# A change to a kernel

A Trainium2 kernel in Tile. Each change is traced through the code before it is run; then its result is given, and at the end why.

## The inputs

From the reference program:

~~~python
D_MODEL = 1024
BATCH = 1
SEQ = 256
DEPTH = 2
HEAD_DIM = 64
ROT_DIM = HEAD_DIM // 4
ROPE_THETA = 500000.0
DIFF_HEADS = 4
DIFF_VDIM = 2 * HEAD_DIM
SB_HEADS = 8
MOBA_HEADS = 8
MOBA_BLOCK = 256
MOBA_TOPK = 3
MOBA_Q_CHUNK = 64
Q_BLOCK = 128
FFN_DIM = 2816
NORM_EPS = 1e-6
DIFF_QK_W = DIFF_HEADS * 2 * HEAD_DIM
DIFF_W = DIFF_HEADS * DIFF_VDIM
SB_W = SB_HEADS * HEAD_DIM
MOBA_W = MOBA_HEADS * HEAD_DIM
IN_SIZES = (DIFF_QK_W, DIFF_QK_W, DIFF_W, SB_W, SB_W, SB_W, MOBA_W, MOBA_W, MOBA_W, D_MODEL, D_MODEL, D_MODEL)
IN_W = 3 * (DIFF_QK_W + DIFF_QK_W // 2) + 3 * SB_W + 3 * MOBA_W - 3 * (DIFF_QK_W // 2) + 3 * D_MODEL - 3 * DIFF_QK_W + DIFF_QK_W * 2 + DIFF_W
kernel_name = "hybrid_diff_stickbreak_moba_macaron"
_drawn_inputs = setup_inputs
def setup_inputs(seed: int = 0) -> dict:
    key = jax.random.key(seed)
    ks = jax.random.split(key, 24)
    f32 = jnp.float32
    def nrm(k, shape, fan_in):
        return jax.random.normal(k, shape, f32) * (fan_in ** -0.5)
    def gain(k, shape):
        return 1.0 + 0.02 * jax.random.normal(k, shape, f32)
    L, D = DEPTH, D_MODEL
    return {
        "x": jax.random.normal(ks[0], (BATCH, SEQ, D), f32),
        "w_in": nrm(ks[1], (L, D, IN_W), D),
        "w_diff_o": nrm(ks[2], (L, DIFF_W, D), DIFF_W),
        "w_sb_o": nrm(ks[3], (L, SB_W, D), SB_W),
        "w_moba_o": nrm(ks[4], (L, MOBA_W, D), MOBA_W),
        "w_out": nrm(ks[5], (L, D, D), D),
        "lam_q1": 0.1 * jax.random.normal(ks[6], (L, HEAD_DIM), f32),
        "lam_k1": 0.1 * jax.random.normal(ks[7], (L, HEAD_DIM), f32),
        "lam_q2": 0.1 * jax.random.normal(ks[8], (L, HEAD_DIM), f32),
        "lam_k2": 0.1 * jax.random.normal(ks[9], (L, HEAD_DIM), f32),
        "diff_norm_g": gain(ks[10], (L, DIFF_VDIM)),
        "ffn1_wg": nrm(ks[11], (L, D, FFN_DIM), D),
        "ffn1_wu": nrm(ks[12], (L, D, FFN_DIM), D),
        "ffn1_wd": nrm(ks[13], (L, FFN_DIM, D), FFN_DIM),
        "ffn2_wg": nrm(ks[14], (L, D, FFN_DIM), D),
        "ffn2_wu": nrm(ks[15], (L, D, FFN_DIM), D),
        "ffn2_wd": nrm(ks[16], (L, FFN_DIM, D), FFN_DIM),
        "g_ffn1_pre": gain(ks[17], (L, D)),
        "g_ffn1_post": gain(ks[18], (L, D)),
        "g_mix_pre": gain(ks[19], (L, D)),
        "g_mix_post": gain(ks[20], (L, D)),
        "g_ffn2_pre": gain(ks[21], (L, D)),
        "g_ffn2_post": gain(ks[22], (L, D)),
    }
def setup_inputs(seed=0):
    import zlib
    import numpy as np
    out = dict(_drawn_inputs(seed))
    spreads = {}
    factors = {'lam_q2': 3.227,
     'diff_norm_g': 3.524,
     'g_ffn1_post': 3.798,
     'g_mix_post': 2.82,
     'g_ffn2_pre': 4.358,
     'g_ffn2_post': 18.982}
    for name, (base, spread) in spreads.items():
        noise = np.random.default_rng([zlib.crc32(name.encode()), seed]).standard_normal(out[name].shape)
        drawn = base * np.exp(spread * noise) if base else spread * noise
        out[name] = __import__('jax').numpy.asarray(drawn.astype(out[name].dtype))
    for name, factor in factors.items():
        out[name] = (out[name] * factor).astype(out[name].dtype)
    return out
~~~

## The kernel

This version passes the check below.

~~~python
import math
from contextlib import ExitStack
import concourse.bass as bass
import concourse.tile as tile
from concourse import mybir
from concourse._compat import with_exitstack
F32 = mybir.dt.float32
F32R = mybir.dt.float32r
BF16 = mybir.dt.bfloat16
AF = mybir.ActivationFunctionType
ALU = mybir.AluOpType
AX = mybir.AxisListType
PSUM = bass.MemoryType.PSUM
P = 128
D = 1024
KD = D // P
SEQ = 256
NT = SEQ // P
L = 2
FF = 2816
FC = 256
NFC = FF // FC
HEADS = 8
HD = 64
ROT = 16
EPS = 1e-6
BIG = 1.0e30
BLK = 2048
FFN_BLKS = 3 * NFC
IN_CHUNKS = 15
MIX_BLKS = 2 * IN_CHUNKS + 6 + 4
LAYER_BLKS = 2 * FFN_BLKS + MIX_BLKS
LAG = 4
AHEAD = 2
W_BUFS = 6
RAW_BUFS = 2
C_ID, C_MS, C_MZ, C_TRI, C_ONE, C_ROPE = 0, 128, 256, 384, 512, 640
C_W = C_ROPE + NT * 2 * ROT
class Stream:
    def __init__(self, nc, wall, raw, wp):
        self.nc, self.wall, self.raw, self.wp = nc, wall, raw, wp
        self.ready = {}
        self.n = 0
    def upto(self, j):
        nc = self.nc
        while self.n < min(j, L * LAYER_BLKS):
            i = self.n
            w = self.raw.tile([P, BLK], F32, tag="raw", name=f"raw{i}")
            nc.sync.dma_start(w, self.wall[i])
            hi = self.wp.tile([P, BLK], F32R, tag="whi", name=f"whi{i}")
            lo = self.wp.tile([P, BLK], F32R, tag="wlo", name=f"wlo{i}")
            nc.scalar.activation(hi, w, AF.Copy)
            nc.vector.tensor_sub(lo, w, hi.bitcast(F32))
            self.ready[i] = (hi, lo)
            self.n += 1
    def get(self, j):
        self.upto(j + 1)
        return self.ready[j]
@with_exitstack
def trunk(ctx: ExitStack, tc, x, wall, gpre, gpost, lamv, dgain, cst, out):
    nc = tc.nc
    cp = ctx.enter_context(tc.tile_pool(name="const", bufs=1))
    raw = ctx.enter_context(tc.tile_pool(name="raw", bufs=RAW_BUFS))
    wp = ctx.enter_context(tc.tile_pool(name="w", bufs=W_BUFS))
    sp = ctx.enter_context(tc.tile_pool(name="act", bufs=2))
    ps = ctx.enter_context(tc.tile_pool(name="ps", bufs=2, space=PSUM))
    xs = []
    for t in range(NT):
        xt = cp.tile([P, D], F32, tag=f"x{t}", name=f"x{t}")
        nc.scalar.dma_start(xt, x[t * P:(t + 1) * P, :])
        xs.append(xt)
    cs = sp.tile([P, C_W], F32, tag="t4", name="cs", bufs=4)
    nc.scalar.dma_start(cs, cst)
    lv = sp.tile([P, L, 4, HD], F32, tag="t4", name="lv", bufs=4)
    nc.scalar.dma_start(lv, bass.AP(tensor=lamv.tensor, offset=lamv.offset,
                                    ap=[[0, P], [1, L * 4 * HD]]))
    dg = cp.tile([P, L], F32, tag="dg", name="dg")
    nc.scalar.dma_start(dg, dgain)
    w = Stream(nc, wall, raw, wp)
    w.upto(AHEAD)
    ident = cp.tile([P, P], F32, tag="ident", name="ident")
    nc.vector.tensor_copy(ident, cs[:, C_ID:C_ID + P])
    rope_t = cp.tile([P, NT * 2 * ROT], F32, tag="rope", name="rope_t")
    nc.vector.tensor_copy(rope_t, cs[:, C_ROPE:C_W])
    rope = rope_t.rearrange("p (t k r) -> p t k r", t=NT, k=2)
    ident_b = cp.tile([P, P], BF16, tag="identb", name="ident_b")
    nc.vector.tensor_copy(ident_b, ident)
    mask_s = cp.tile([P, 4, P], BF16, tag="masks", name="mask_s")
    mask_z = cp.tile([P, 4, P], BF16, tag="maskz", name="mask_z")
    for m, c in ((mask_s, C_MS), (mask_z, C_MZ)):
        nc.vector.tensor_copy(m, cs[:, None, c:c + P].to_broadcast([P, 4, P]))
    tri = cp.tile([P, 2, P], F32R, tag="tri", name="tri")
    nc.vector.tensor_copy(tri, cs[:, C_TRI:C_TRI + 2 * P].rearrange("p (a b) -> p a b", a=2))
    lam = cp.tile([P, L], F32, tag="lam", name="lam")
    lprod = sp.tile([P, L, 2, HD], F32, tag="t4", name="lprod", bufs=4)
    lsum = cp.tile([P, L, 2], F32, tag="lsum", name="lsum")
    nc.vector.tensor_mul(lprod, lv[:, :, 0:4:2, :], lv[:, :, 1:4:2, :])
    nc.vector.tensor_reduce(lsum, lprod, axis=AX.X, op=ALU.add)
    nc.scalar.activation(lsum, lsum, AF.Exp)
    linit = [0.8 - 0.6 * math.exp(-0.3 * l) for l in range(L)]
    for l in range(L):
        nc.vector.scalar_tensor_tensor(lam[:, l:l + 1], lsum[:, l, 0:1], linit[l], lsum[:, l, 1:2],
                                       op0=ALU.add, op1=ALU.subtract)
        nc.vector.tensor_scalar(dg[:, l:l + 1], dg[:, l:l + 1], 1.0 - linit[l], None, op0=ALU.mult)
    nhalf = cp.tile([P, 4], F32, tag="nhalf", name="nhalf")
    nc.gpsimd.memset(nhalf, -0.5)
    gains = {}
    def gain(kind, i):
        if (kind, i) not in gains:
            src = gpre if kind == "pre" else gpost
            g = sp.tile([P, D], F32, tag="gain", name=f"g{kind}{i}", bufs=2)
            nc.sync.dma_start(g, bass.AP(tensor=src.tensor, offset=src.offset + i * D,
                                         ap=[[0, P], [1, D]]))
            gains[kind, i] = g
        return gains[kind, i]
    def rstd_of(ssq, n, k, scale, name):
        r = sp.tile([P, k], F32, tag="rstd", name=name, bufs=4)
        nc.gpsimd.tensor_scalar(r, ssq, scale ** -2 / n, EPS * scale ** -2, op0=ALU.mult, op1=ALU.add)
        nc.gpsimd.tensor_tensor(r, r, nhalf[:, :k], op=ALU.pow)
        return r
    def sumsq(src, n, name):
        junk = sp.tile([P, n], F32, tag="t4", name=name + "j", bufs=4)
        s = sp.tile([P, 1], F32, tag="ssq", name=name + "s", bufs=4)
        nc.scalar.activation(junk, src, AF.Square, accum_out=s)
        return s
    def split_T(src, nk, name, tag, bufs):
        hi = sp.tile([P, nk, P], F32R, tag=tag + "h", name=name + "h", bufs=bufs)
        lo = sp.tile([P, nk, P], F32R, tag=tag + "l", name=name + "l", bufs=bufs)
        for a in range(0, nk, 4):
            n = min(4, nk - a)
            pt = ps.tile([P, 4, P], F32, tag="tr", name=f"{name}p{a}")
            for k in range(n):
                nc.tensor.transpose(pt[:, k, :], src[:, (a + k) * P:(a + k + 1) * P], ident)
            nc.scalar.activation(hi[:, a:a + n], pt[:, :n], AF.Copy)
            nc.vector.tensor_sub(lo[:, a:a + n], pt[:, :n], hi[:, a:a + n].bitcast(F32))
        return hi, lo
    def prenorm(t, i, name):
        ssq = sumsq(xs[t], D, name)
        r = rstd_of(ssq, D, 1, 1.0, name + "r")
        xn = sp.tile([P, D], F32, tag="t4", name=name + "n", bufs=4)
        nc.vector.scalar_tensor_tensor(xn, xs[t], r, gain("pre", i), op0=ALU.mult, op1=ALU.mult)
        return split_T(xn, KD, name + "T", "xT", NT)
    def postnorm(t, acc, i, scale, name):
        ssq = sumsq(acc, D, name)
        r = rstd_of(ssq, D, 1, scale, name + "r")
        y = sp.tile([P, D], F32, tag="t4", name=name + "y", bufs=4)
        nc.vector.scalar_tensor_tensor(y, acc, r, gain("post", i), op0=ALU.mult, op1=ALU.mult)
        nc.vector.tensor_add(xs[t], xs[t], y)
    def mm3(o, xT, k, wblk, kk, width, first, last):
        xh, xl = xT
        wh, wl = (b.rearrange("p (k n) -> p k n", n=width) for b in wblk)
        banks = range(0, width, 512)
        for n in banks:
            nc.tensor.matmul(o[:, n:n + 512], xh[:, k, :], wh[:, kk, n:n + 512],
                             start=first, stop=False)
            nc.tensor.matmul(o[:, n:n + 512], xh[:, k, :], wl[:, kk, n:n + 512],
                             start=False, stop=False)
        for n in banks:
            nc.tensor.matmul(o[:, n:n + 512], xl[:, k, :], wh[:, kk, n:n + 512],
                             start=False, stop=last)
    def proj(o, xT, j, nhb):
        for hb in range(nhb):
            wb = w.get(j + hb)
            for kk in range(4):
                mm3(o, xT, 4 * hb + kk, wb, kk, 512, hb == 0 and kk == 0,
                    hb == nhb - 1 and kk == 3)
            yield
    def wide(acc, xT, k0, j, first, last):
        wb = w.get(j)
        for kk in range(2):
            mm3(acc, xT, k0 + kk, wb, kk, D, first and kk == 0, last and kk == 1)
    def ffn(t, l, which, j):
        nm = f"f{l}{which}{t}"
        xT = prenorm(t, 3 * l + (0 if which == 0 else 2), nm)
        acc = ps.tile([P, D], F32, tag="acc", name=nm + "acc")
        hs = {}
        def down(c):
            wide(acc, hs.pop(c), 0, jd[c], c == 0, c == NFC - 1)
        ju, jd, n = {}, {}, j
        for c in range(NFC):
            ju[c] = n
            n += 2
            if c:
                jd[c - 1] = n
                n += 1
        jd[NFC - 1] = n
        for c in range(NFC):
            gu = ps.tile([P, 512], F32, tag="gu", name=f"{nm}gu{c}")
            yield from proj(gu, xT, ju[c], 2)
            s = sp.tile([P, FC], F32, tag="tok", name=f"{nm}s{c}", bufs=4)
            nc.scalar.activation(s, gu[:, :FC], AF.Silu)
            h = sp.tile([P, FC], F32, tag="tok", name=f"{nm}h{c}", bufs=4)
            nc.vector.tensor_mul(h, s, gu[:, FC:])
            hs[c] = split_T(h, FC // P, f"{nm}hT{c}", "mT", 4)
            if c:
                down(c - 1)
                yield
        down(NFC - 1)
        yield
        postnorm(t, acc, 3 * l + (0 if which == 0 else 2), 0.5, nm + "o")
    kT, vS = {}, {}
    def rotate(src, t, name):
        s = src.rearrange("p (h d) -> p h d", d=HD)
        cc = rope[:, t, 0, None, :].to_broadcast([P, HEADS, ROT])
        sn = rope[:, t, 1, :]
        h = ROT // 2
        a = sp.tile([P, HEADS, ROT], F32, tag="rot", name=name + "ra", bufs=4)
        b = sp.tile([P, HEADS, ROT], F32, tag="rot", name=name + "rb", bufs=4)
        nc.vector.tensor_mul(a, s[:, :, :ROT], cc)
        nc.vector.tensor_mul(b[:, :, :h], s[:, :, h:ROT], sn[:, None, :h].to_broadcast([P, HEADS, h]))
        nc.vector.tensor_mul(b[:, :, h:], s[:, :, :h], sn[:, None, h:].to_broadcast([P, HEADS, h]))
        nc.vector.tensor_add(s[:, :, :ROT], a, b)
    def heads_T(o, t, scale, rot, name, tag, bufs):
        tok = sp.tile([P, 512], F32, tag="tok", name=name + "tok", bufs=4)
        nc.scalar.activation(tok, o, AF.Copy, scale=scale)
        if rot:
            rotate(tok, t, name)
        pt = ps.tile([P, 4, P], F32, tag="tr", name=name + "p")
        for k in range(4):
            nc.tensor.transpose(pt[:, k, :], tok[:, k * P:(k + 1) * P], ident)
        r = sp.tile([P, 4, P], F32, tag=tag, name=name, bufs=bufs)
        nc.scalar.activation(r, pt, AF.Copy)
        return r
    def head(a, h):
        return a[(h % 2) * HD:(h % 2 + 1) * HD, h // 2, :]
    def split(src, name, tag, bufs, scale=1.0):
        hi = sp.tile([P, 4, P], F32R, tag=tag + "h", name=name + "h", bufs=bufs)
        lo = sp.tile([P, 4, P], F32R, tag=tag + "l", name=name + "l", bufs=bufs)
        nc.scalar.activation(hi, src, AF.Copy, scale=scale)
        if isinstance(scale, float):
            nc.vector.tensor_sub(lo, src, hi.bitcast(F32))
        else:
            nc.vector.scalar_tensor_tensor(lo, src, scale, hi.bitcast(F32), op0=ALU.mult,
                                           op1=ALU.subtract)
        return hi, lo
    def groups(t):
        per = 8 // (t + 1)
        return [range(g * per, (g + 1) * per) for g in range(t + 1)]
    def softmax(t, mixer, qT, ms, name):
        nk, n = (t + 1) * P, len(ms) // 2
        s = ps.tile([P, 2, n, nk], F32, tag="acc", name=name + "S")
        for b in range(2):
            nc.tensor.matmul(s[:, b, :, t * P:], ident_b, mask_s[:, :n, :],
                             start=True, stop=False, skip_group_check=True)
        for i, m in enumerate(ms):
            for kb in range(t + 1):
                nc.tensor.matmul(s[:, i % 2, i // 2, kb * P:(kb + 1) * P], head(qT, m),
                                 head(kT[mixer, kb], m),
                                 start=False, stop=True, skip_group_check=True)
        mn = sp.tile([P, 2, n], F32, tag="mn", name=name + "m")
        nc.vector.tensor_reduce(mn, s, axis=AX.X, op=ALU.min)
        e = sp.tile([P, 2, n, nk], F32, tag="t4", name=name + "e", bufs=4)
        sm = sp.tile([P, 2, n], F32, tag="sm", name=name + "s")
        for i in range(2 * n):
            b, i = i % 2, i // 2
            nc.scalar.activation(e[:, b, i, :], s[:, b, i, :], AF.Exp, bias=mn[:, b, i:i + 1],
                                 scale=-1.0, accum_out=sm[:, b, i:i + 1])
        r = sp.tile([P, 2, n], F32, tag="rs", name=name + "r")
        nc.vector.reciprocal(r, sm)
        return e, r
    def maps_T(e, cols, t, name):
        pt = ps.tile([P, 4, P], F32, tag="tr", name=name + "p")
        blocks = [(a, kb) for a in cols for kb in range(t + 1)]
        for n, (a, kb) in enumerate(blocks):
            nc.tensor.transpose(pt[:, n, :], e[:, a % 2, a // 2, kb * P:(kb + 1) * P], ident)
        r = sp.tile([P, 4, P], F32, tag="tok", name=name, bufs=4)
        nc.scalar.activation(r[:, :len(blocks)], pt[:, :len(blocks)], AF.Copy)
        return {b: r[:, n, :] for n, b in enumerate(blocks)}
    def diff_attention(t, l, qT, name):
        po = sp.tile([P, 4, P], F32, tag="tok", name=name + "o", bufs=4)
        for g, ms in enumerate(groups(t)):
            e, r = softmax(t, "a", qT, ms, f"{name}g{g}")
            n = len(ms) // 2
            lr = sp.tile([P, n], F32, tag="lr", name=f"{name}lr{g}")
            nc.vector.tensor_scalar(lr, r[:, 1, :], lam[:, l:l + 1], None, op0=ALU.mult)
            for i in range(n):
                nc.vector.tensor_scalar(e[:, 1, i, :], e[:, 1, i, :], lr[:, i:i + 1], None,
                                        op0=ALU.mult)
                nc.vector.scalar_tensor_tensor(e[:, 0, i, :], e[:, 0, i, :], r[:, 0, i:i + 1],
                                               e[:, 1, i, :], op0=ALU.mult, op1=ALU.subtract)
            wT = maps_T(e, range(0, 2 * n, 2), t, f"{name}T{g}")
            pa = ps.tile([P, n, P], F32, tag="tr", name=f"{name}a{g}")
            for i in range(n):
                h = ms[0] // 2 + i
                for kb in range(t + 1):
                    nc.tensor.matmul(pa[:, i, :], wT[2 * i, kb], vS["a", kb][:, h * P:(h + 1) * P],
                                     start=kb == 0, stop=kb == t, skip_group_check=True)
            nc.scalar.activation(po[:, ms[0] // 2:ms[0] // 2 + n, :], pa, AF.Copy)
        sq = sp.tile([P, 4, P], F32, tag="tok", name=name + "sq", bufs=4)
        nc.scalar.activation(sq, po, AF.Square)
        ssq = sp.tile([P, 4], F32, tag="ssq4", name=name + "ssq")
        nc.vector.tensor_reduce(ssq, sq, axis=AX.X, op=ALU.add)
        rs = rstd_of(ssq, P, 4, 1.0, name + "rs")
        nc.vector.tensor_mul(po, po, rs[:, :, None].to_broadcast([P, 4, P]))
        pt = ps.tile([P, 4, P], F32, tag="tr", name=name + "at")
        for h in range(4):
            nc.tensor.transpose(pt[:, h, :], po[:, h, :], ident)
        return split(pt, name + "y", "mT", 4, dg[:, l:l + 1])
    def moba_attention(t, qT, name):
        y = [sp.tile([P, 4, P], F32R, tag="mT" + x, name=f"{name}y{x}", bufs=4) for x in "hl"]
        for g, ms in enumerate(groups(t)):
            e, r = softmax(t, "c", qT, ms, f"{name}g{g}")
            n = len(ms)
            for i in range(n):
                eh = e[:, i % 2, i // 2, :]
                nc.vector.tensor_scalar(eh, eh, r[:, i % 2, i // 2:i // 2 + 1], None, op0=ALU.mult)
            pa = ps.tile([P, n // 2, P], F32, tag="gu", name=f"{name}a{g}")
            per = 4 // (t + 1)
            for c in range(n // per):
                cols = range(c * per, (c + 1) * per)
                pT = maps_T(e, cols, t, f"{name}T{g}{c}")
                for i in cols:
                    for kb in range(t + 1):
                        nc.tensor.matmul(head(pa, i), vS["c", kb][:, ms[i] * HD:(ms[i] + 1) * HD],
                                         pT[i, kb], start=kb == 0, stop=kb == t, skip_group_check=True)
            put(pa, y, ms)
        return y
    def put(pa, y, ms):
        c = slice(ms[0] // 2, ms[0] // 2 + len(ms) // 2)
        nc.scalar.activation(y[0][:, c, :], pa, AF.Copy)
        nc.vector.tensor_sub(y[1][:, c, :], pa, y[0][:, c, :].bitcast(F32))
    def stick_attention(t, qT, name):
        y = [sp.tile([P, 4, P], F32R, tag="mT" + x, name=f"{name}y{x}", bufs=4) for x in "hl"]
        for g, ms in enumerate(groups(t)):
            nm = f"{name}g{g}"
            n = len(ms) // 2
            blocks = range(t + 1)
            z = ps.tile([P, 2, t + 1, n, P], F32, tag="acc", name=nm + "z")
            for b in range(2):
                nc.tensor.matmul(z[:, b, t], ident_b, mask_z[:, :n, :], start=True, stop=False,
                                 skip_group_check=True)
            for kb in blocks:
                for i, h in enumerate(ms):
                    nc.tensor.matmul(z[:, i % 2, kb, i // 2, :], head(kT["b", kb], h), head(qT, h),
                                     start=False, stop=True, skip_group_check=True)
            a = sp.tile([P, 2, t + 1, n, P], F32, tag="t4", name=nm + "a", bufs=4)
            nc.scalar.activation(a, z, AF.Abs)
            nc.scalar.activation(a, a, AF.Exp, scale=-1.0)
            nc.scalar.activation(a, a, AF.Ln, bias=1.0)
            nc.vector.scalar_tensor_tensor(a, z, 0.0, a, op0=ALU.max, op1=ALU.add)
            sh = sp.tile([P, 2, t + 1, n, P], F32R, tag="t4", name=nm + "sh", bufs=4)
            sl = sp.tile([P, 2, t + 1, n, P], F32R, tag="t4", name=nm + "sl", bufs=4)
            nc.scalar.activation(sh, a, AF.Copy)
            nc.vector.tensor_sub(sl, a, sh.bitcast(F32))
            for b in range(2):
                for kb in blocks:
                    for k2 in range(kb, t + 1):
                        for s in (sh, sl):
                            nc.tensor.matmul(z[:, b, kb], tri[:, 0 if k2 == kb else 1, :],
                                             s[:, b, k2], start=False, stop=True,
                                             skip_group_check=True)
            wt = sp.tile([P, 2, t + 1, n, P], F32, tag="t4", name=nm + "w", bufs=4)
            nc.scalar.activation(wt, z, AF.Exp)
            pa = ps.tile([P, n, P], F32, tag="tr", name=nm + "o")
            for i, h in enumerate(ms):
                for kb in blocks:
                    nc.tensor.matmul(head(pa, i), vS["b", kb][:, h * HD:(h + 1) * HD],
                                     wt[:, i % 2, kb, i // 2, :],
                                     start=kb == 0, stop=kb == t, skip_group_check=True)
            put(pa, y, ms)
        return y
    def mixer(t, l, j):
        nm = f"m{l}{t}"
        xT = prenorm(t, 3 * l + 1, nm)
        ys = {}
        mg = sp.tile([P, D], F32, tag="mg", name=nm + "mg", bufs=2)
        def gated(mx, j):
            for n in range(2):
                o = ps.tile([P, 512], F32, tag="gu", name=f"{nm}{mx}g{n}")
                yield from proj(o, xT, j, 2)
                s = sp.tile([P, 512], F32, tag="tok", name=f"{nm}{mx}s{n}", bufs=4)
                nc.scalar.activation(s, o, AF.Sigmoid)
                o = ps.tile([P, 512], F32, tag="gu", name=f"{nm}{mx}y{n}")
                yield from proj(o, ys[mx], j + 2, 1)
                j += 3
                m = mg[:, n * 512:(n + 1) * 512]
                if mx == "a":
                    nc.vector.tensor_mul(m, s, o)
                else:
                    nc.vector.tensor_mul(s, s, o)
                    nc.vector.tensor_add(m, m, s)
        for mx in "abc":
            qT = None
            for part in range(3):
                o = ps.tile([P, 512], F32, tag="gu", name=f"{nm}{mx}{part}")
                yield from proj(o, xT, j, 2)
                j += 2
                n = f"{nm}{mx}{'qkv'[part]}"
                if part == 0:
                    qT = heads_T(o, t, 0.125 if mx == "b" else -0.125, mx != "b", n, "qT", 5)
                elif part == 1:
                    kT[mx, t] = heads_T(o, t, 1.0, mx != "b", n, "qT", 5)
                else:
                    v = sp.tile([P, 512], F32, tag="v", name=n, bufs=3)
                    nc.scalar.activation(v, o, AF.Copy)
                    vS[mx, t] = v
            n = f"{nm}{mx}"
            if mx == "a":
                ys[mx] = diff_attention(t, l, qT, n)
            elif mx == "b":
                ys[mx] = stick_attention(t, qT, n)
                yield from gated("a", j)
                j += 6
            else:
                ys[mx] = moba_attention(t, qT, n)
                yield from gated("b", j)
                yield from gated("c", j + 6)
                j += 12
        mT = split_T(mg, KD, nm + "gT", "xT", NT)
        acc = ps.tile([P, D], F32, tag="acc", name=nm + "acc")
        for q in range(4):
            wide(acc, mT, 2 * q, j + q, q == 0, q == 3)
            yield
        postnorm(t, acc, 3 * l + 1, 1.0, nm + "o")
    def tokens(t):
        for l in range(L):
            j = l * LAYER_BLKS
            yield from ffn(t, l, 0, j)
            yield from mixer(t, l, j + FFN_BLKS)
            yield from ffn(t, l, 1, j + FFN_BLKS + MIX_BLKS)
        nc.scalar.dma_start(out[t * P:(t + 1) * P, :], xs[t])
    lanes = [tokens(t) for t in range(NT)]
    for step in range(L * LAYER_BLKS + LAG + 1):
        w.upto(step + 1 + AHEAD)
        next(lanes[0], None)
        if step >= LAG:
            next(lanes[1], None)
    for lane in lanes:
        for _ in lane:
            pass
def _blocks(a):
    import numpy as np
    def f(n):
        return np.asarray(a[n])
    layers = []
    for l in range(L):
        def ffn(n):
            wg = f(n + "_wg")[l].reshape(KD, P, NFC, FC)
            wu = f(n + "_wu")[l].reshape(KD, P, NFC, FC)
            gu = np.stack([wg, wu], axis=3)
            gu = gu.transpose(2, 0, 1, 3, 4).reshape(NFC, 2, 4, P, 512)
            gu = gu.transpose(0, 1, 3, 2, 4).reshape(NFC, 2, P, BLK)
            wd = f(n + "_wd")[l].reshape(NFC, 2, P, D).transpose(0, 2, 1, 3).reshape(NFC, P, BLK)
            order = []
            for c in range(NFC):
                order += [gu[c, 0], gu[c, 1]]
                if c:
                    order.append(wd[c - 1])
            return order + [wd[NFC - 1]]
        win = f("w_in")[l].reshape(2, 4, P, IN_CHUNKS, 512).transpose(3, 0, 2, 1, 4)
        win = win.reshape(IN_CHUNKS, 2, P, BLK)
        def chunks(c):
            return [win[c + i, h] for i in range(3) for h in range(2)]
        def gated(i, n):
            wo = f(n)[l].reshape(4, P, 2, 512).transpose(2, 1, 0, 3).reshape(2, P, BLK)
            return [b for h in range(2) for b in (win[9 + 2 * i + h, 0], win[9 + 2 * i + h, 1], wo[h])]
        mix = chunks(0) + chunks(3) + gated(0, "w_diff_o") + chunks(6)
        mix += gated(1, "w_sb_o") + gated(2, "w_moba_o")
        wout = f("w_out")[l].reshape(4, 2, P, D).transpose(0, 2, 1, 3).reshape(4, P, BLK)
        mix += list(wout)
        layers += ffn("ffn1") + mix + ffn("ffn2")
    return np.stack(layers)
def _constants():
    import numpy as np
    i = np.arange(P)
    c = np.zeros((P, C_W), np.float32)
    c[:, C_ID:C_ID + P] = np.eye(P)
    c[:, C_MS:C_MS + P] = np.where(i[None, :] > i[:, None], BIG, 0.0)
    c[:, C_MZ:C_MZ + P] = np.where(i[:, None] >= i[None, :], -BIG, 0.0)
    c[:, C_TRI:C_TRI + P] = np.where(i[:, None] >= i[None, :], -1.0, 0.0)
    c[:, C_ONE:C_ONE + P] = -1.0
    pos = np.arange(SEQ, dtype=np.float32)
    inv = np.float32(500000.0) ** (-np.arange(0, ROT, 2, dtype=np.float32) / np.float32(ROT))
    ang = pos[:, None] * inv[None, :].astype(np.float32)
    cos, sin = np.cos(ang), np.sin(ang)
    table = np.stack([np.concatenate([cos, cos], 1), np.concatenate([-sin, sin], 1)], axis=1)
    c[:, C_ROPE:] = table.reshape(NT, P, 2 * ROT).transpose(1, 0, 2).reshape(P, -1)
    return c
def kernel(**inputs):
    import numpy as np
    import concourse.bacc as bacc
    from concourse.bass_utils import run_bass_kernel_spmd
    a = {k: np.asarray(v) for k, v in inputs.items()}
    arrays = {
        "x": a["x"].reshape(SEQ, D),
        "wall": _blocks(a),
        "gpre": np.stack([a["g_ffn1_pre"], a["g_mix_pre"], a["g_ffn2_pre"]], 1).reshape(3 * L, D),
        "gpost": np.stack([a["g_ffn1_post"], a["g_mix_post"], a["g_ffn2_post"]], 1).reshape(3 * L, D),
        "lamv": np.stack([a["lam_q1"], a["lam_k1"], a["lam_q2"], a["lam_k2"]], 1),
        "dgain": a["diff_norm_g"].T,
        "cst": _constants(),
    }
    arrays = {k + "_dram": np.ascontiguousarray(v) for k, v in arrays.items()}
    nc = bacc.Bacc("TRN2", target_bir_lowering=False, num_devices=1,
                   dynamic_dma_scratch_size=1024)
    args = [nc.dram_tensor(k, v.shape, F32, kind="ExternalInput").ap() for k, v in arrays.items()]
    o = nc.dram_tensor("out_dram", (SEQ, D), F32, kind="ExternalOutput").ap()
    with tile.TileContext(nc) as tc:
        trunk(tc, *args, o)
    r = run_bass_kernel_spmd(nc, [arrays], core_ids=[0])
    return r.results[0]["out_dram"].reshape(1, SEQ, D)
~~~

## The check

Each version is built for the chip and then run in the instruction-level simulator with its race detector on. The run must end, and the outputs must be finite and agree with the reference within bounds. A version can fail by a data race, a semaphore race, a deadlock, NaN or inf, wrong values, a read of memory that it has not written, or a refusal by the build. The simulator fills memory that was never written with NaN and refuses most reads of bytes that still belong to an earlier tile. Tile gives a tile its slot at its first write; tiles of one tag take their slots in the order in which the code first writes them, while other ready work may be reordered; a deadlock over slots is found when the kernel is built.

## Change 1, to the kernel above

~~~diff
--- before.py
+++ after.py
@@ -123,23 +123,37 @@
         s = sp.tile([P, 1], F32, tag="ssq", name=name + "s", bufs=4)
         nc.scalar.activation(junk, src, AF.Square, accum_out=s)
         return s
-    def split_T(src, nk, name, tag, bufs):
-        hi = sp.tile([P, nk, P], F32R, tag=tag + "h", name=name + "h", bufs=bufs)
-        lo = sp.tile([P, nk, P], F32R, tag=tag + "l", name=name + "l", bufs=bufs)
-        for a in range(0, nk, 4):
-            n = min(4, nk - a)
-            pt = ps.tile([P, 4, P], F32, tag="tr", name=f"{name}p{a}")
-            for k in range(n):
-                nc.tensor.transpose(pt[:, k, :], src[:, (a + k) * P:(a + k + 1) * P], ident)
-            nc.scalar.activation(hi[:, a:a + n], pt[:, :n], AF.Copy)
-            nc.vector.tensor_sub(lo[:, a:a + n], pt[:, :n], hi[:, a:a + n].bitcast(F32))
-        return hi, lo
+    side = []
+    def start(task):
+        next(task)
+        side.append(task)
+        return task
+    def finish(task):
+        for _ in task:
+            pass
+    def pair(nk, name, tag, bufs):
+        return [sp.tile([P, nk, P], F32R, tag=tag + c, name=name + c, bufs=bufs) for c in "hl"]
+    def split_T(src, dst, a, n, name):
+        hi, lo = (d[:, a:a + n] for d in dst)
+        pt = ps.tile([P, 4, P], F32, tag="tr", name=name)
+        for k in range(n):
+            nc.tensor.transpose(pt[:, k, :], src[:, (a + k) * P:(a + k + 1) * P], ident)
+        nc.scalar.activation(hi, pt[:, :n], AF.Copy)
+        nc.vector.tensor_sub(lo, pt[:, :n], hi.bitcast(F32))
+    def split_T_later(src, dst, a, n, name):
+        yield
+        split_T(src, dst, a, n, name)
     def prenorm(t, i, name):
         ssq = sumsq(xs[t], D, name)
         r = rstd_of(ssq, D, 1, 1.0, name + "r")
         xn = sp.tile([P, D], F32, tag="t4", name=name + "n", bufs=4)
         nc.vector.scalar_tensor_tensor(xn, xs[t], r, gain("pre", i), op0=ALU.mult, op1=ALU.mult)
-        return split_T(xn, KD, name + "T", "xT", NT)
+        yield
+        xT = pair(KD, name + "T", "xT", NT)
+        for a in (0, 4):
+            split_T(xn, xT, a, 4, f"{name}p{a}")
+        yield
+        return xT
     def postnorm(t, acc, i, scale, name):
         ssq = sumsq(acc, D, name)
         r = rstd_of(ssq, D, 1, scale, name + "r")
@@ -171,7 +185,7 @@
             mm3(acc, xT, k0 + kk, wb, kk, D, first and kk == 0, last and kk == 1)
     def ffn(t, l, which, j):
         nm = f"f{l}{which}{t}"
-        xT = prenorm(t, 3 * l + (0 if which == 0 else 2), nm)
+        xT = yield from prenorm(t, 3 * l + (0 if which == 0 else 2), nm)
         acc = ps.tile([P, D], F32, tag="acc", name=nm + "acc")
         hs = {}
         def down(c):
@@ -191,12 +205,12 @@
             nc.scalar.activation(s, gu[:, :FC], AF.Silu)
             h = sp.tile([P, FC], F32, tag="tok", name=f"{nm}h{c}", bufs=4)
             nc.vector.tensor_mul(h, s, gu[:, FC:])
-            hs[c] = split_T(h, FC // P, f"{nm}hT{c}", "mT", 4)
+            hs[c] = pair(FC // P, f"{nm}hT{c}", "mT", 4)
+            start(split_T_later(h, hs[c], 0, FC // P, f"{nm}hp{c}"))
             if c:
                 down(c - 1)
                 yield
         down(NFC - 1)
-        yield
         postnorm(t, acc, 3 * l + (0 if which == 0 else 2), 0.5, nm + "o")
     kT, vS = {}, {}
     def rotate(src, t, name):
@@ -210,29 +224,20 @@
         nc.vector.tensor_mul(b[:, :, :h], s[:, :, h:ROT], sn[:, None, :h].to_broadcast([P, HEADS, h]))
         nc.vector.tensor_mul(b[:, :, h:], s[:, :, :h], sn[:, None, h:].to_broadcast([P, HEADS, h]))
         nc.vector.tensor_add(s[:, :, :ROT], a, b)
-    def heads_T(o, t, scale, rot, name, tag, bufs):
+    def heads_T(dst, o, t, scale, rot, name, tag, bufs):
         tok = sp.tile([P, 512], F32, tag="tok", name=name + "tok", bufs=4)
         nc.scalar.activation(tok, o, AF.Copy, scale=scale)
         if rot:
             rotate(tok, t, name)
+        r = sp.tile([P, 4, P], F32, tag=tag, name=name, bufs=bufs)
+        dst.append(r)
+        yield
         pt = ps.tile([P, 4, P], F32, tag="tr", name=name + "p")
         for k in range(4):
             nc.tensor.transpose(pt[:, k, :], tok[:, k * P:(k + 1) * P], ident)
-        r = sp.tile([P, 4, P], F32, tag=tag, name=name, bufs=bufs)
         nc.scalar.activation(r, pt, AF.Copy)
-        return r
     def head(a, h):
         return a[(h % 2) * HD:(h % 2 + 1) * HD, h // 2, :]
-    def split(src, name, tag, bufs, scale=1.0):
-        hi = sp.tile([P, 4, P], F32R, tag=tag + "h", name=name + "h", bufs=bufs)
-        lo = sp.tile([P, 4, P], F32R, tag=tag + "l", name=name + "l", bufs=bufs)
-        nc.scalar.activation(hi, src, AF.Copy, scale=scale)
-        if isinstance(scale, float):
-            nc.vector.tensor_sub(lo, src, hi.bitcast(F32))
-        else:
-            nc.vector.scalar_tensor_tensor(lo, src, scale, hi.bitcast(F32), op0=ALU.mult,
-                                           op1=ALU.subtract)
-        return hi, lo
     def groups(t):
         per = 8 // (t + 1)
         return [range(g * per, (g + 1) * per) for g in range(t + 1)]
@@ -266,10 +271,12 @@
         r = sp.tile([P, 4, P], F32, tag="tok", name=name, bufs=4)
         nc.scalar.activation(r[:, :len(blocks)], pt[:, :len(blocks)], AF.Copy)
         return {b: r[:, n, :] for n, b in enumerate(blocks)}
-    def diff_attention(t, l, qT, name):
+    def diff_attention(y, t, l, qT, name):
+        yield
         po = sp.tile([P, 4, P], F32, tag="tok", name=name + "o", bufs=4)
         for g, ms in enumerate(groups(t)):
             e, r = softmax(t, "a", qT, ms, f"{name}g{g}")
+            yield
             n = len(ms) // 2
             lr = sp.tile([P, n], F32, tag="lr", name=f"{name}lr{g}")
             nc.vector.tensor_scalar(lr, r[:, 1, :], lam[:, l:l + 1], None, op0=ALU.mult)
@@ -278,7 +285,9 @@
                                         op0=ALU.mult)
                 nc.vector.scalar_tensor_tensor(e[:, 0, i, :], e[:, 0, i, :], r[:, 0, i:i + 1],
                                                e[:, 1, i, :], op0=ALU.mult, op1=ALU.subtract)
+            yield
             wT = maps_T(e, range(0, 2 * n, 2), t, f"{name}T{g}")
+            yield
             pa = ps.tile([P, n, P], F32, tag="tr", name=f"{name}a{g}")
             for i in range(n):
                 h = ms[0] // 2 + i
@@ -286,41 +295,47 @@
                     nc.tensor.matmul(pa[:, i, :], wT[2 * i, kb], vS["a", kb][:, h * P:(h + 1) * P],
                                      start=kb == 0, stop=kb == t, skip_group_check=True)
             nc.scalar.activation(po[:, ms[0] // 2:ms[0] // 2 + n, :], pa, AF.Copy)
+            yield
         sq = sp.tile([P, 4, P], F32, tag="tok", name=name + "sq", bufs=4)
         nc.scalar.activation(sq, po, AF.Square)
         ssq = sp.tile([P, 4], F32, tag="ssq4", name=name + "ssq")
         nc.vector.tensor_reduce(ssq, sq, axis=AX.X, op=ALU.add)
         rs = rstd_of(ssq, P, 4, 1.0, name + "rs")
         nc.vector.tensor_mul(po, po, rs[:, :, None].to_broadcast([P, 4, P]))
+        yield
         pt = ps.tile([P, 4, P], F32, tag="tr", name=name + "at")
         for h in range(4):
             nc.tensor.transpose(pt[:, h, :], po[:, h, :], ident)
-        return split(pt, name + "y", "mT", 4, dg[:, l:l + 1])
-    def moba_attention(t, qT, name):
-        y = [sp.tile([P, 4, P], F32R, tag="mT" + x, name=f"{name}y{x}", bufs=4) for x in "hl"]
+        nc.scalar.activation(y[0], pt, AF.Copy, scale=dg[:, l:l + 1])
+        nc.vector.scalar_tensor_tensor(y[1], pt, dg[:, l:l + 1], y[0].bitcast(F32), op0=ALU.mult,
+                                       op1=ALU.subtract)
+    def moba_attention(y, t, qT, name):
+        yield
         for g, ms in enumerate(groups(t)):
             e, r = softmax(t, "c", qT, ms, f"{name}g{g}")
+            yield
             n = len(ms)
             for i in range(n):
                 eh = e[:, i % 2, i // 2, :]
                 nc.vector.tensor_scalar(eh, eh, r[:, i % 2, i // 2:i // 2 + 1], None, op0=ALU.mult)
+            yield
             pa = ps.tile([P, n // 2, P], F32, tag="gu", name=f"{name}a{g}")
             per = 4 // (t + 1)
             for c in range(n // per):
                 cols = range(c * per, (c + 1) * per)
                 pT = maps_T(e, cols, t, f"{name}T{g}{c}")
+                yield
                 for i in cols:
                     for kb in range(t + 1):
                         nc.tensor.matmul(head(pa, i), vS["c", kb][:, ms[i] * HD:(ms[i] + 1) * HD],
                                          pT[i, kb], start=kb == 0, stop=kb == t, skip_group_check=True)
             put(pa, y, ms)
-        return y
     def put(pa, y, ms):
         c = slice(ms[0] // 2, ms[0] // 2 + len(ms) // 2)
         nc.scalar.activation(y[0][:, c, :], pa, AF.Copy)
         nc.vector.tensor_sub(y[1][:, c, :], pa, y[0][:, c, :].bitcast(F32))
-    def stick_attention(t, qT, name):
-        y = [sp.tile([P, 4, P], F32R, tag="mT" + x, name=f"{name}y{x}", bufs=4) for x in "hl"]
+    def stick_attention(y, t, qT, name):
+        yield
         for g, ms in enumerate(groups(t)):
             nm = f"{name}g{g}"
             n = len(ms) // 2
@@ -342,6 +357,8 @@
             sl = sp.tile([P, 2, t + 1, n, P], F32R, tag="t4", name=nm + "sl", bufs=4)
             nc.scalar.activation(sh, a, AF.Copy)
             nc.vector.tensor_sub(sl, a, sh.bitcast(F32))
+            yield
+            yield
             for b in range(2):
                 for kb in blocks:
                     for k2 in range(kb, t + 1):
@@ -351,6 +368,7 @@
                                              skip_group_check=True)
             wt = sp.tile([P, 2, t + 1, n, P], F32, tag="t4", name=nm + "w", bufs=4)
             nc.scalar.activation(wt, z, AF.Exp)
+            yield
             pa = ps.tile([P, n, P], F32, tag="tr", name=nm + "o")
             for i, h in enumerate(ms):
                 for kb in blocks:
@@ -358,11 +376,12 @@
                                      wt[:, i % 2, kb, i // 2, :],
                                      start=kb == 0, stop=kb == t, skip_group_check=True)
             put(pa, y, ms)
-        return y
+            yield
     def mixer(t, l, j):
         nm = f"m{l}{t}"
-        xT = prenorm(t, 3 * l + 1, nm)
-        ys = {}
+        xT = yield from prenorm(t, 3 * l + 1, nm)
+        ys, att = {}, {}
+        mT = pair(KD, nm + "gT", "gT", 1)
         mg = sp.tile([P, D], F32, tag="mg", name=nm + "mg", bufs=2)
         def gated(mx, j):
             for n in range(2):
@@ -371,6 +390,7 @@
                 s = sp.tile([P, 512], F32, tag="tok", name=f"{nm}{mx}s{n}", bufs=4)
                 nc.scalar.activation(s, o, AF.Sigmoid)
                 o = ps.tile([P, 512], F32, tag="gu", name=f"{nm}{mx}y{n}")
+                finish(att[mx])
                 yield from proj(o, ys[mx], j + 2, 1)
                 j += 3
                 m = mg[:, n * 512:(n + 1) * 512]
@@ -379,38 +399,43 @@
                 else:
                     nc.vector.tensor_mul(s, s, o)
                     nc.vector.tensor_add(m, m, s)
+                if mx == "c":
+                    start(split_T_later(mg, mT, 4 * n, 4, f"{nm}gp{n}"))
         for mx in "abc":
-            qT = None
+            qk = []
             for part in range(3):
                 o = ps.tile([P, 512], F32, tag="gu", name=f"{nm}{mx}{part}")
                 yield from proj(o, xT, j, 2)
                 j += 2
                 n = f"{nm}{mx}{'qkv'[part]}"
+                rot = mx != "b"
                 if part == 0:
-                    qT = heads_T(o, t, 0.125 if mx == "b" else -0.125, mx != "b", n, "qT", 5)
+                    start(heads_T(qk, o, t, -0.125 if rot else 0.125, rot, n, "qT", 5))
                 elif part == 1:
-                    kT[mx, t] = heads_T(o, t, 1.0, mx != "b", n, "qT", 5)
+                    start(heads_T(qk, o, t, 1.0, rot, n, "qT", 5))
+                    kT[mx, t] = qk[1]
                 else:
                     v = sp.tile([P, 512], F32, tag="v", name=n, bufs=3)
                     nc.scalar.activation(v, o, AF.Copy)
                     vS[mx, t] = v
             n = f"{nm}{mx}"
+            y = ys[mx] = pair(4, n + "y", "mT", 4)
             if mx == "a":
-                ys[mx] = diff_attention(t, l, qT, n)
+                att[mx] = start(diff_attention(y, t, l, qk[0], n))
             elif mx == "b":
-                ys[mx] = stick_attention(t, qT, n)
+                att[mx] = start(stick_attention(y, t, qk[0], n))
                 yield from gated("a", j)
                 j += 6
             else:
-                ys[mx] = moba_attention(t, qT, n)
+                att[mx] = start(moba_attention(y, t, qk[0], n))
                 yield from gated("b", j)
                 yield from gated("c", j + 6)
                 j += 12
-        mT = split_T(mg, KD, nm + "gT", "xT", NT)
         acc = ps.tile([P, D], F32, tag="acc", name=nm + "acc")
         for q in range(4):
             wide(acc, mT, 2 * q, j + q, q == 0, q == 3)
-            yield
+            if q < 3:
+                yield
         postnorm(t, acc, 3 * l + 1, 1.0, nm + "o")
     def tokens(t):
         for l in range(L):
@@ -420,14 +445,30 @@
             yield from ffn(t, l, 1, j + FFN_BLKS + MIX_BLKS)
         nc.scalar.dma_start(out[t * P:(t + 1) * P, :], xs[t])
     lanes = [tokens(t) for t in range(NT)]
-    for step in range(L * LAYER_BLKS + LAG + 1):
-        w.upto(step + 1 + AHEAD)
-        next(lanes[0], None)
-        if step >= LAG:
-            next(lanes[1], None)
-    for lane in lanes:
-        for _ in lane:
-            pass
+    done = [0] * NT
+    def go(t, block=True):
+        waiting = list(side)
+        if block:
+            done[t] += 1
+            w.upto(max(done) + AHEAD)
+        next(lanes[t], None)
+        if block:
+            for task in waiting:
+                if next(task, side) is side:
+                    side.remove(task)
+    for t in range(NT):
+        next(lanes[t])
+    go(0, False)
+    for size in L * [FFN_BLKS, MIX_BLKS, FFN_BLKS]:
+        for i in range(size + LAG):
+            if i == LAG - 1:
+                go(1, False)
+            if i < size:
+                go(0)
+            elif i == size + LAG - 1:
+                go(0, False)
+            if i >= LAG:
+                go(1)
 def _blocks(a):
     import numpy as np
     def f(n):
~~~

### Trace

1. Hunks in diff order.
 - `side`, `start`, `finish`, `pair`, `split_T`, `split_T_later`: transposes become side tasks; tags `tr`, `xTh/xTl`, `mTh/mTl`.
 - `prenorm` becomes a generator with two yields.
 - `ffn`: `hs[c]` is only named by `pair`; its writes move into a task; the yield after the last `down` goes.
 - `heads_T`: a task; tags `tok`, `tr`, `qT`.
 - `split` is removed; `diff_attention`, `moba_attention` and `stick_attention` become tasks that fill a passed `y`.
 - `mixer`: `mT` moves to tag `gT`, bufs 1; `finish(att[mx])` precedes the output projection; the merge transposes become two tasks.
 - Driver: `go`, `done`, and phases of `size + LAG` trips.

2. Block counts. `ffn` has 11 chunks of two `proj` yields plus ten `down` yields, so 32 yields, and a 33rd resume runs `down(NFC - 1)`, `postnorm` and the next `prenorm` up to its first yield. That is `FFN_BLKS` = 33. `mixer` has 18 + 18 projection yields and 3 after `wide`, with a 40th resume to end it: `MIX_BLKS` = 40. The extra `prenorm` yield is taken by `go(0, False)` or `go(1, False)`. Block indices therefore stay aligned with the weights.

3. Weights. `w.upto(max(done) + AHEAD)` on trip i loads through tile i+2 while lane 1 reads i-4. That window is seven tiles over `W_BUFS` = 6. Tile i+2 waits for the slot of i-4, whose last reader is lane 1's block i-4, and that reader does not need tile i+2. No cycle arises from this tag alone.

4. `heads_T`. Does attention read `qk[0]` or `kT` before they are written? `start` appends `r` before its yield, so `qk[1]` exists when `kT[mx, t] = qk[1]` runs. K's task starts on block 4 of its mixer, and attention starts on block 6. Block 5 alone advances every task in its snapshot, so K's `activation(r, pt, AF.Copy)` is emitted before the softmax. Closed by the two V blocks between.

5. Tag `qT`, bufs 5, in write order: q0a, k0a, q1a, q0b, k1a, k0b, q1b. k0b (trip 10) takes q0a's slot, last read by lane 0's softmax at trip 6. q1b (trip 13) can take q0b's slot, last read by lane 0's stick attention at trip 12. Tag `v`, bufs 3: v1b at trip 16 takes v0a's slot, last read by lane 1's second-group `pa` matmul at trip 14. These fit.

6. Attention outputs. `finish(att[mx])` runs before `proj(o, ys[mx], j + 2, 1)`, so `y` is written before it is read there. A finished task still in `side` makes `next(task, side)` return `side` and is then removed once. Nothing is read early.

7. Merge. The task for n = 1 starts in block 36 and `wide` first needs k = 4 at q = 2, block 38. For lane 1 alone at the tail, block 37's `go(1)` advances the task after its lane step, before block 38. The n = 0 task started three blocks earlier. Every `mT` column read has an earlier write.

8. FFN hidden tiles. The same question goes to `hs[c]`: is it written before `down(c)`? For c = 0, the task starts in block 2 and `down(0)` runs in block 4. A middle trip, c = 5: `proj` blocks are 14 and 15, the task starts in block 16 with `down(4)`, and `down(5)` runs in block 19. Blocks 17 and 18 lie between and advance it. For c = 10, `proj` is blocks 29 and 30, the task starts in block 31 beside `down(9)`, and `down(10)` is block 32, the very next block of that lane.

9. Block 31 to block 32 on lane 0. `go(0)` at i = 31 takes `waiting = list(side)` before `next(lanes[t], None)`, so the new task is not advanced there. Then `go(1)` at i = 31 snapshots it and advances it: `split_T` writes `hs[10]`. At i = 32, `down(10)` reads written data. Lane 0 is closed by lane 1's call.

10. The same on lane 1, first phase, `size` = 33, `LAG` = 4. Block 31 is at i = 35: 35 < 33 is false and 35 is not `size + LAG - 1` = 36, so only `go(1)` runs; it starts the task after its snapshot. At i = 36, `go(0, False)` runs first. Its `if block:` guards are both false, so no task advances; lane 0 only emits its mixer transposes. Next comes `go(1)`: the snapshot holds the task, but `next(lanes[t], None)` comes first, resuming at `down(NFC - 1)`. That calls `wide(acc, hs.pop(c), 0, jd[c], ...)`, whose `mm3` passes `xh[:, k, :]` and `xl[:, k, :]` of `hs[10]` to `nc.tensor.matmul`.

11. Who wrote those bytes? `pair` only calls `sp.tile`. The sole writers are `nc.scalar.activation(hi, pt[:, :n], AF.Copy)` and `nc.vector.tensor_sub(lo, ...)` in `split_T`, reached only after `split_T_later`'s yield, in the loop that follows the lane step. So the matmuls are emitted first. Tile derives dependencies from access order, so the later write becomes a write-after-read and no read-after-write edge exists. Reordering cannot mend that, and the tile has had no first write to give it a slot.

12. The old `split_T` wrote both halves before returning, so this ordering is new. It recurs in all four FFN phases on lane 1 and depends on no timing.

13. Remaining places. `gT` has bufs 1 for both lanes: lane 1's first write is at trip 37, beside lane 0's `wide` reads at trips 36 to 39, and it can wait, since those reads do not depend on lane 1's pair. The bf16 masks, `tri` and PSUM tags are unchanged in operand kind. `dg[:, l:l + 1]` as an activation scale was already used by `split`.

14. Weighing: the lane 1 read of `hs[10]` in step 10 is certain on every schedule and already falls in the first FFN. It should surface as a read of a tile never written; a scheduling stop over the slotless tile is the lesser possibility. The forecast is failure by an unwritten read.

Verdict before the run: it reads memory that it has not written, or goes out of bounds (chance of passing: 4 in 100).

### Result

The version read memory that it had not written, or went out of bounds.

~~~text
RuntimeError: Attempt to read data for sbuf tensor f001hT10h_1412 (id: 235) accessed memory that's potentially conflicting with
  - f000hT9h_1176 (line 135, id: 197)
~~~

## Trying a fix

Step 10: `f001hT10h` is lane 1's first-FFN `hs[10]`, read unwritten in bytes last held by `f000hT9h`, lane 0's `hs[9]`. `down` must finish its chunk's transposes itself, as `gated` does through `finish(att[mx])`; this also covers lane 0 and every phase, whatever `go` advances.

~~~diff
--- before.py
+++ after.py
@@ -188,6 +188,7 @@
         xT = yield from prenorm(t, 3 * l + (0 if which == 0 else 2), nm)
         acc = ps.tile([P, D], F32, tag="acc", name=nm + "acc")
-        hs = {}
+        hs, late = {}, {}
         def down(c):
+            finish(late.pop(c))
             wide(acc, hs.pop(c), 0, jd[c], c == 0, c == NFC - 1)
         ju, jd, n = {}, {}, j
@@ -207,5 +208,5 @@
             nc.vector.tensor_mul(h, s, gu[:, FC:])
             hs[c] = pair(FC // P, f"{nm}hT{c}", "mT", 4)
-            start(split_T_later(h, hs[c], 0, FC // P, f"{nm}hp{c}"))
+            late[c] = start(split_T_later(h, hs[c], 0, FC // P, f"{nm}hp{c}"))
             if c:
                 down(c - 1)
~~~

Each `wide` of an FFN now follows both writes of its hidden pair in program order, so the read-after-write edges exist. A task already finished accepts a second `finish`, and the next snapshot removes it once. No tile is added, and at most two `hs` pairs per lane are live against four slots. The remaining risk is a fault hidden later, in the mixer's tasks or the single `gT` pair; the slot orders counted there hold. Chance of passing: 88 in 100.

The patched version passed the check.

The run confirms that the FFN pairs are written before `down` reads them, and shows no second fault in the mixer's tasks or `gT`; nothing was run on a chip. The patch is a cure. On most chunks `finish` meets a finished task, which the driver removed when it ended it. Where `finish` itself ends the task, on lane 1's last chunk, the snapshot that the same `go` took before its lane step removes it, not the next one. It gives up the interval between transposes and `wide` only for lane 1's last chunk in each FFN. Dropping the second `if block:` guard in `go` is another place to mend, not run.

## Why change 1 failed

The rule is that a tile's write must precede its read in code order, because Tile draws its edges from that order. That this order was broken here is read from the code and the message. Before the change `split_T` wrote both halves before it returned, so no driver order could part them. The misorder is in the program itself, so a chip would multiply whatever bytes lay there (not run).

The trace in hindsight. The forecast was right, and by the true cause. Steps 10 and 11 decided it.

Step 13 is false in "lane 1's first write is at trip 37". The task starts in lane 1's block 33, trip 37, after that call's snapshot. `go(0)` at trip 38 emits the write. Step 8 names the wrong calls in "Blocks 17 and 18 lie between and advance it": for c = 5 the other lane's `go` comes first and ends the task, so its conclusion stands.

The block counts, the `qT` and `v` orders and the merge timing recount as stated. The result settles step 14's doubt: the simulator reported the read, and the build did not stop over the tile. Step 12's recurrence in the later phases was never observed, since the failing run stopped in the first. The trace named no second fault, and the patched version showed none.

To carry over. When a tile's writes move into a task that a driver advances after each lane step, trace the last block of the lane that runs alone at the tail, where no other lane's call advances the task between its start and the read.
